# Conditioned transformer block with stick-breaking attention, causal pooling and gated feed-forward

A Trainium2 kernel in Tile, and a series of changes to it. Each change is traced through the code, then its result is given.

The kernel normalises and modulates the tokens and projects them chunk by chunk into queries, keys, values and pooling inputs, with each fp32 operand split into a high and a low part for the tensor engine. In the attention loop `weights_step` forms scores in PSUM and two sigmoids of them, `scan_step` multiplies up the remaining stick on the vector engine, `turn_step` transposes the weights, and `values_step` accumulates the outputs. The second half of the projections runs between attention steps through the generator `fill`, and `run_small` issues the pooling work one operation at a time. The mix and a gated feed-forward follow. Every tile belongs to a tag with a fixed number of slots; Tile orders the accesses and lets a first write wait until an earlier tile of its tag is released.

## The inputs

The reference program's inputs, by name, type and shape:

~~~text
x: float32 [1, 2048, 1024]
c: float32 [1, 1024]
w_cond: float32 [1, 1024, 6144]
b_cond: float32 [1, 6144]
g_mix_pre: float32 [1, 1024]
g_mix_post: float32 [1, 1024]
w_in: float32 [1, 1024, 2048]
w_pool: float32 [1, 4, 128, 128]
pool_scale: float32 [1, 512]
w_out: float32 [1, 1024, 1024]
g_ffn_pre: float32 [1, 1024]
g_ffn_post: float32 [1, 1024]
w_gate: float32 [1, 1024, 2816]
w_up: float32 [1, 1024, 2816]
w_down: float32 [1, 2816, 1024]
~~~

## The kernel

This version passes the check below. Parts that the changes do not touch are left out, as marked.

~~~python
import itertools
from contextlib import ExitStack
import concourse.bass as bass
import concourse.tile as tile
from concourse import mybir
from concourse.masks import make_identity
from concourse._compat import with_exitstack
F32 = mybir.dt.float32
F32R = mybir.dt.float32r
AF = mybir.ActivationFunctionType
ALU = mybir.AluOpType
ET = mybir.EngineType
PSUM = bass.MemoryType.PSUM
DRAM = bass.MemoryType.DRAM
P = 128
S = 2048
D = 1024
KC = D // P
HK = KC // 2
HEADS = 8
DH = 64
SBW = 512
NG = 4
DFF = 2816
NF = DFF // P
TB = 512
NTB = S // TB
NT = S // P
EPS = 1e-6
NEG = -1e30
LAG = 2
OFF = 7
PRB = 6
FT = {"sr": 4, "p1": 1, "u2": 2, "u3": 2, "u4": 1, "cu": 2, "s": 6, "gs": 3, "tr": 4, "gf": 1}
PAIRS, HELD = 6, 4
RB = PAIRS - 1
LOAD_AT = (-20, -8)
SPLIT_AT = ((-14, -11, -8, -5), (-8, -6, -4, -2))
@with_exitstack
def block_kernel(ctx, tc, x, c, w_cond, b_cond, g_mix_pre, g_mix_post, w_in, w_pool,
# ... lines 41 to 46 left out
    w_pool = w_pool[0]
    def raw(ap):
        return ap.bitcast(F32)
    def split(hi, lo, src, low=nc.vector):
        nc.scalar.copy(hi, src)
        low.tensor_tensor(lo, src, raw(hi), ALU.subtract)
    def rows(w):
        return w.rearrange("(kc p) n -> p kc n", p=P)
    def mm3(ps, terms, first=True, last=True):
        n = len(terms)
        for i, ((lh, ll), (rh, rl)) in enumerate(terms):
            nc.tensor.matmul(ps, lh, rh, start=first and i == 0, stop=False)
            nc.tensor.matmul(ps, lh, rl, start=False, stop=False)
            nc.tensor.matmul(ps, ll, rh, start=False, stop=last and i == n - 1)
    def open_pool(stack, name, bufs=1, side=None):
        kw = {"side": side} if side else {}
        return stack.enter_context(tc.tile_pool(name=name, bufs=bufs, reuse_waits="tile", **kw))
    dram = ctx.enter_context(tc.tile_pool(name="dram", bufs=1, space=DRAM))
    const = ctx.enter_context(tc.tile_pool(name="const", bufs=1))
    def dt(name, shape):
        return dram.tile(shape, F32, tag=name, name=name)
# ... lines 68 to 81 left out
    ident = const.tile([P, P], F32, tag="ident", name="ident")
    make_identity(nc, ident)
    mhalf = const.tile([P, 1], F32, tag="mhalf", name="mhalf")
    nc.vector.memset(mhalf, -0.5)
    mods = {n: const.tile([P, KC], F32, tag=n, name=n) for n in ("am", "bm", "af", "bf")}
    fx = None
    def ft(tag, name, shape=(P, TB)):
        return fx.tile(list(shape), F32, tag=tag, bufs=FT[tag], name=name)
    def rstd_of(pool, ss, name):
        v = pool.tile([P, 1], F32, tag="rs_v", bufs=2, name=f"{name}_v")
        nc.vector.tensor_scalar(v, ss, 1.0 / D, EPS, ALU.mult, ALU.add)
        r = pool.tile([P, 1], F32, tag="rs_r", bufs=4, name=f"{name}_r")
        nc.gpsimd.tensor_tensor(r, v, mhalf, ALU.pow)
        return r
    def modulated_t(pool, new_ps, xs, a, b, name):
        for half in range(2):
# ... lines 98 to 101 left out
            h32 = ft("tr", f"{name}_h{half}", (P, 4, P)) if pool is fx else pool.tile([P, 4, P], F32, tag="h32", bufs=4, name=f"{name}_h{half}")
# ... lines 103 to 114 left out
    psp = ctx.enter_context(tc.tile_pool(name="ps1", bufs=2, space=PSUM, reuse_waits="tile"))
# ... lines 116 to 118 left out
    def psum(tag, bufs, name):
        return psp.tile([P, TB], F32, tag=tag, bufs=bufs, name=name)
    turn = [0]
    def mm_ps(name, alone=False):
        turn[0] += 1
        return z_ps(name) if turn[0] % 2 and not alone else mm_only(name)
    def bank_cycle(*tags):
        tags = itertools.cycle(tags)
        return lambda name: psum(next(tags), 1, name)
    z_ps, t_ps, av_ps, mm_only = bank_cycle("z0", "z1", "z2"), bank_cycle("w0", "w1"), bank_cycle("a0", "a1"), bank_cycle("mm")
    ident_r = c1.tile([P, P], F32R, tag="ident_r", name="ident_r")
    nc.vector.tensor_copy(ident_r, ident)
    ones = c1.tile([P, P], F32, tag="ones", name="ones")
    nc.vector.memset(ones, 1.0)
    one = ones[:, 0:1]
    ones_r = c1.tile([P, P], F32R, tag="ones_r", name="ones_r")
    nc.vector.tensor_copy(ones_r, ones)
    neg32 = c1.tile([P, P], F32, tag="neg32", name="neg32")
# ... lines 137 to 139 left out
    neg_r = c1.tile([P, P], F32R, tag="neg_r", name="neg_r")
    nc.vector.tensor_copy(neg_r, neg32)
    rcnt = c1.tile([P, 16], F32, tag="rcnt", name="rcnt")
    for j in range(16):
        nc.gpsimd.memset(rcnt[:, j:j + 1], 1.0 / (j + 1))
    colv = c1.tile([P, 68], F32, tag="colv", name="colv")
    cs = c1.tile([P, KC], F32, tag="cs", name="cs")
    halo = [c1.tile([P, 16], F32, tag=f"halo{g}", name=f"halo{g}") for g in range(NG)]
# ... lines 148 to 158 left out
    c_sb = cond.tile([P, KC], F32, tag="c", bufs=1, name="c_sb")
    nc.sync.dma_start(c_sb, c[0].rearrange("(p kc) -> p kc", p=P))
    vrows = cond.tile([P, P], F32, tag="vrows", bufs=1, name="vrows")
# ... lines 162 to 170 left out
    wc_rows = w_cond.rearrange("(p kc) n -> p kc n", p=P)
    def cond_load(part, kc, wc):
        nc.sync.dma_start(wc, wc_rows[:, kc, part * D:(part + 1) * D])
        return wc
    def cond_step(acc, kc, wc):
        if kc == 0:
            nc.vector.tensor_scalar_mul(acc, wc, cs[:, 0:1])
        else:
            nc.vector.scalar_tensor_tensor(acc, wc, cs[:, kc:kc + 1], acc, ALU.mult, ALU.add)
    def new_wc(name):
        return cond.tile([P, D], F32, tag="wc", bufs=4, name=name)
    def new_acc(part):
        return cond.tile([P, D], F32, tag="acc", bufs=2, name=f"acc{part}")
    def column_part(acc, part, dst):
        ps = t_ps(f"cp{part}")
        for kc in range(KC):
# ... lines 187 to 189 left out
    def plus_one_times(dst, g0):
        nc.vector.scalar_tensor_tensor(dst, dst, 1.0, colv[:, g0:g0 + KC], ALU.add, ALU.mult)
    def gate_part(acc, part, g_post, dst):
        hi, lo = (tokp.tile([P, D], F32R, tag=tag, name=f"gs{part}{tag}") for tag in ("xt", "xs"))
        split(hi, lo, acc)
        g = spare[:, 2 + part // 5]
        nc.sync.dma_start(g, g_post.partition_broadcast(P))
        for _ in range(4):
            yield
        for half in range(2):
            cols = slice(half * TB, (half + 1) * TB)
            ps = z_ps(f"gp{part}_{half}")
            nc.tensor.matmul(ps, ones_r, hi[:, cols], start=True, stop=False)
            nc.tensor.matmul(ps, ones_r, lo[:, cols], start=False, stop=True)
            nc.vector.tensor_tensor(g[:, cols], g[:, cols], ps, ALU.mult)
        nc.sync.dma_start(dst, g)
    last_sum = {}
    def cond_sums(part, acc):
        if part in (2, 5):
            b = cond.tile([1, D], F32, tag="brow", bufs=1, name=f"br{part}")
            nc.sync.dma_start(b, b_cond[0:1, part * D:(part + 1) * D])
        for kc in range(KC):
            wc = cond_load(part, kc, new_wc(f"wc{part}_{kc}") if kc < 6 else spare[:, kc - 6])
            if kc < 6:
                cond_step(acc, kc, wc)
            else:
                nc.scalar.mul(wc, wc, cs[:, kc:kc + 1])
                other = wc if kc == 6 else other
                if kc == 7:
                    nc.gpsimd.tensor_tensor(wc, wc, other, ALU.add)
                    last_sum[part] = wc
            if kc == 0 and part in (2, 5):
                nc.vector.tensor_tensor(acc[0:1, :], acc[0:1, :], b, ALU.add)
            yield
    def cond_end(part, acc):
        yield
        yield
        nc.vector.tensor_tensor(acc, acc, last_sum.pop(part), ALU.add)
        for _ in range(1 if part in (2, 5) else 4):
            yield
        if part in (2, 5):
            yield from gate_part(acc, part, *((g_mix_post, gmd) if part == 2 else (g_ffn_post, gfd)))
        else:
            column_part(acc, part, mods["bf" if part == 3 else "af"])
# ... lines 234 to 247 left out
    def normed_rows(tb, j, xs=None):
        t0 = tb * TB + j * P
        xt = tokp.tile([P, D], F32, tag="xt", name=f"xt{tb}_{j}")
        ss = tokp.tile([P, 1], F32, tag="ss", name=f"ss{tb}_{j}")
        if xs is None:
            xs = tokp.tile([P, D], F32, tag="xs", name=f"xs{tb}_{j}")
            nc.sync.dma_start(xt, xf[t0:t0 + P, :])
            nc.scalar.activation(xs, xt, AF.Square, accum_out=ss)
        else:
            nc.scalar.activation(xt, xs, AF.Square, accum_out=ss)
            xt = xs
        r = rstd_of(tokp, ss, f"x{tb}_{j}")
        if tb == 1:
            return lambda: nc.scalar.mul(xs, xt, r) if j % 2 else nc.vector.tensor_scalar_mul(xs, xt, r)
        nc.vector.tensor_scalar_mul(xs, xt, r)
        return xs
    def tokens(tb, k, cols=slice(0, TB)):
        if tb == 1:
            both = ht[1][k // HK]
            return both[:, 0, k % HK, cols], both[:, 1, k % HK, cols]
        return ht[tb][0][:, k, cols], ht[tb][1][:, k, cols]
    def new_tokens(tb):
        pool = {0: ha, 2: hb, 3: ha}[tb]
        ht[tb] = (pool.tile([P, KC, TB], F32R, tag="hi", name=f"hth{tb}"),
                  pool.tile([P, KC, TB], F32R, tag="lo", name=f"htl{tb}"))
    def put_tokens(tb, j, xs):
        hi, lo = ht[tb]
        cols = slice(j * P, (j + 1) * P)
        for kcs, h32 in modulated_t(tokp, t_ps, xs, mods["am"], mods["bm"], f"x{tb}_{j}"):
            eng = nc.gpsimd if kcs.start == 0 else nc.vector
            def low(h=hi[:, kcs, cols], l=lo[:, kcs, cols], src=h32, eng=eng):
                nc.scalar.copy(h, src)
                eng.tensor_tensor(l, src, raw(h), ALU.subtract)
# ... lines 281 to 294 left out
    def store_qk(tb, ps, dst, name):
        pool, tag, bufs = (tokp, "e", 2) if tb < 2 else (wst, "e", 1)
        both = pool.tile([P, 2, TB], F32R, tag=tag, bufs=bufs, name=f"{name}_{tb}")
        split(both[:, 0], both[:, 1], ps)
        nc.sync.dma_start(dst[tb].rearrange("l p t -> p l t"), raw(both))
    def pool_ops(tb, ps, g):
        win = 2 << g
        u = up.tile([P, 16 + TB], F32, tag="u", name=f"u{g}_{tb}")
        m = None
        if tb > 1:
            m = up.tile([P, TB], F32, tag="um", name=f"um{g}_{tb}")
# ... lines 306 to 318 left out
        while step < win:
            cur = up.tile([P, 16 + TB], F32, tag=f"us{n % 2}", name=f"us{g}_{tb}_{step}")
# ... lines 321 to 323 left out
        if m is None:
            m = up.tile([P, TB], F32, tag="um", name=f"um{g}_{tb}")
        def mean():
# ... lines 327 to 331 left out
            if tb == 0:
                first = up.tile([P, 16], F32, tag="uf", name=f"uf{g}")
                nc.vector.tensor_tensor(first[:, 0:win], prev[:, 16:16 + win], rcnt[:, 0:win], ALU.mult)
                nc.vector.tensor_tensor(m[:, 0:win], first[:, 0:win], u[:, 16:16 + win], ALU.subtract)
            nc.sync.dma_start(mtd[tb][4 + g], m)
        yield mean
    small, urgent = [], []
    attending = False
    def run_small():
        if urgent:
            urgent.pop(0)()
        elif small:
            op = next(small[0], None)
            if op is None:
                small.pop(0)
                run_small()
            else:
                op()
    base = {"q": 0, "k": SBW, "u": 3 * SBW}
    def chunk_load(chunk, th, pair=None):
        kind, m = chunk
        nm = f"w{kind}{m}_{th}"
        w32 = wst.tile([P, KC, P], F32, tag="w32", name=f"{nm}_32")
        n0 = base[kind] + m * P
        nc.sync.dma_start(w32, rows(w_in)[:, :, n0:n0 + P])
        return (w32, *(pair or (wsp.tile([P, KC, P], F32R, tag="wh", name=f"{nm}_h"),
                                wsp.tile([P, KC, P], F32R, tag="wl", name=f"{nm}_l"))))
    def chunk_split(c, part):
        ks = slice(2 * part, 2 * part + 2)
        split(c[1][:, ks, :], c[2][:, ks, :], c[0][:, ks, :], nc.gpsimd)
    def pieces(th, chunks, tasks, loaded):
        loaded = dict(enumerate(loaded))
        todo = {}
        for n in {n: 0 for n, _ in tasks if n not in loaded}:
            at = KC * [n for n, _ in tasks].index(n)
            todo.setdefault(at + LOAD_AT[th], []).append((n, None))
            for part in range(4):
                todo.setdefault(at + SPLIT_AT[th][part], []).append((n, part))
        for at in sorted(at for at in todo if at < 0):
            for n, part in todo[at]:
                loaded[n] = chunk_load(chunks[n], th)
        for i, (n, tb) in enumerate(tasks):
            kind, m = chunks[n]
            ps = mm_ps(f"{kind}{m}_{tb}", attending)
            for k in range(KC):
                if k == 0 and th and todo.get(KC * i, [(0, 0)])[0][1] is None:
                    loaded[todo[KC * i][0][0]] = chunk_load(chunks[todo[KC * i][0][0]], th)
                    todo[KC * i].pop(0)
                w = loaded[n]
                mm3(ps, [((w[1][:, k, :], w[2][:, k, :]), tokens(tb, k))],
                    first=k == 0, last=k == KC - 1)
                for c, part in todo.get(KC * i + k, ()):
                    if part is None:
                        loaded[c] = chunk_load(chunks[c], th)
                    else:
                        chunk_split(loaded[c], part)
                if k == KC - 1:
                    take_chunk(chunks[n], tb, ps)
                run_small()
                yield
            if th == 1:
                yield
    def take_chunk(chunk, tb, ps):
        kind, m = chunk
        if kind == "u":
            ops = pool_ops(tb, ps, m)
            urgent.append(next(ops))
            small.append(ops)
        else:
            urgent.append(lambda: store_qk(tb, ps, (qd if kind == "q" else kd)[m], f"{kind}{m}"))
# ... lines 402 to 413 left out
    def store_v(tb, j, ps, pool):
        ve = tokp.tile([P, HEADS, 2, DH], F32R, tag="e", bufs=2, name=f"ve{tb}_{j}")
        split(ve[:, :, 0, :], ve[:, :, 1, :], ps.rearrange("p (h d) -> p h d", d=DH))
        nc.sync.dma_start(vd[tb][j * P:(j + 1) * P], raw(ve.rearrange("p h l d -> p h (l d)")))
    def drain_small():
        while small or urgent:
            run_small()
    def weave(main, sides):
        done = [0] * len(sides)
        for n, _ in enumerate(main):
            for i, (ops, first, every) in enumerate(sides):
                if n >= first + done[i] * every:
                    done[i] += 1
                    next(ops, None)
        for ops, _, _ in sides:
            for _ in ops:
                pass
    chunks = [("q", 0), ("k", 0), ("q", 1), ("u", 0), ("k", 1), ("u", 1), ("q", 2), ("u", 2), ("k", 2),
              ("u", 3), ("q", 3), ("k", 3)]
    early = [hb.tile([P, 4, D], F32, tag=tag, name=f"early_{tag}") for tag in ("hi", "lo")]
# ... lines 434 to 436 left out
    turned = hc.tile([P, KC, TB], F32, tag="hi", name="turned")
    wcs = hc.tile([P, 4, 2, TB], F32, tag="lo", name="wcs")
    loaded = []
    def row_load(tb, j):
        t0 = tb * TB + j * P
        nc.sync.dma_start(early[tb][:, j, :], xf[t0:t0 + P, :])
        return early[tb][:, j, :]
    ready = [row_load(0, j) for j in range(4)]
    for j in range(4):
        normed_rows(0, j, ready[j])
    acc0 = new_acc(0)
    sums = z_ps("am")
    row = cond.tile([1, TB], F32, tag="brow", bufs=1, name="am_row")
    acc1 = cond.tile([P, 2, TB], F32, tag="acc", bufs=2, name="acc1")
    halves = [slice(half * TB, (half + 1) * TB) for half in range(2)]
    def turn_rows(j):
        for half in range(2):
            pt = t_ps(f"x0_{j}_pt{half}")
            for k in range(4):
                nc.tensor.transpose(pt[:, k * P:(k + 1) * P], ready[j][:, (4 * half + k) * P:(4 * half + k + 1) * P], ident)
            dst = turned[:, 4 * half:4 * half + 4, j * P:(j + 1) * P]
            src = pt.rearrange("p (k t) -> p k t", t=P)
            if half:
                nc.scalar.copy(dst, src)
            else:
                nc.vector.tensor_copy(dst, src)
    def sums_load(half, pair):
        two = wcs[:, pair]
        nc.sync.dma_start(two, wc_rows[:, 2 * pair:2 * pair + 2, halves[half]])
        wc = cond.tile([P, 2, TB], F32, tag="wc", bufs=4, name=f"wc1_{half}_{pair}")
        nc.sync.dma_start(wc, wc_rows[:, 2 * pair:2 * pair + 2, D + half * TB:D + (half + 1) * TB])
        return two, wc
    def sums_step(half, pair, two, wc):
        for kk in range(2):
            kc = 2 * pair + kk
            cond_step(acc0[:, halves[half]], kc, two[:, kk])
            if not half:
                nc.tensor.matmul(sums[0:1, :], cs[:, kc:kc + 1], wc[:, kk], start=kc == 0, stop=kc == KC - 1)
            elif not kk:
                cond_step(acc1[:, 0], kc, wc[:, kk])
            else:
                nc.scalar.mul(wc[:, kk] if pair else acc1[:, 1], wc[:, kk], cs[:, kc:kc + 1])
                if pair:
                    nc.gpsimd.tensor_tensor(acc1[:, 1], acc1[:, 1], wc[:, kk], ALU.add)
    def sums_end(half):
        ks = slice(4 * half, 4 * half + 4)
        if not half:
            nc.scalar.copy(row, sums[0:1, :])
        else:
            nc.vector.tensor_tensor(acc1[:, 0], acc1[:, 0], acc1[:, 1], ALU.add)
        ps = t_ps(f"am_columns{half}")
        for kc in range(4 * half, 4 * half + 4):
            nc.tensor.matmul(ps[:, KC + kc:KC + kc + 1], acc0[:, kc * P:(kc + 1) * P], ones[:, 0:1], start=True, stop=True)
        for kc in range(4 * half, 4 * half + 4):
            cols = slice(kc % 4 * P, (kc % 4 + 1) * P)
            if half:
                nc.tensor.matmul(ps[:, kc:kc + 1], acc1[:, 0, cols], ones[:, 0:1], start=True, stop=True)
            else:
                nc.tensor.matmul(ps[:, kc:kc + 1], row[0:1, cols], ones[0:1, 0:1], start=True, stop=True)
        am, bm = mods["am"][:, ks], mods["bm"][:, ks]
        nc.vector.tensor_tensor(bm, ps[:, KC + 4 * half:KC + 4 * half + 4], colv[:, ks], ALU.add)
        nc.vector.tensor_tensor(am, ps[:, ks], colv[:, KC + 4 * half:KC + 4 * half + 4], ALU.add)
        nc.vector.scalar_tensor_tensor(am, am, 1.0, colv[:, 48 + 4 * half:52 + 4 * half], ALU.add, ALU.mult)
    def modulate(tb, kc, src):
        hi, lo = tokens(tb, kc)
        a, b = mods["am"][:, kc:kc + 1], mods["bm"][:, kc:kc + 1]
        h32 = tokp.tile([P, TB], F32, tag="h32", bufs=4, name=f"h{tb}_{kc}")
        nc.scalar.activation(hi, src, AF.Identity, bias=b, scale=a)
        nc.vector.tensor_scalar(h32, src, a, b, ALU.mult, ALU.add)
        (nc.gpsimd, nc.vector)[kc % 2].tensor_tensor(lo, h32, raw(hi), ALU.subtract)
    def modulate0(*ks):
        for kc in ks:
            modulate(0, kc, turned[:, kc, :])
    def turn1(kc):
        pt = t_ps(f"x1_{kc}")
        for j in range(4):
            nc.tensor.transpose(pt[:, j * P:(j + 1) * P], early1[j][:, kc * P:(kc + 1) * P], ident)
        modulate(1, kc, pt)
    first_ps = {}
    first_banks = {(0, 0): mm_only, (0, 1): av_ps, (1, 1): av_ps}
    def first_products(n, tb, *ks):
        if (n, tb) not in first_ps:
            first_ps[n, tb] = first_banks.get((n, tb), z_ps)(f"first{n}_{tb}")
        ps = first_ps[n, tb]
        for k in ks:
            mm3(ps, [((loaded[n][1][:, k, :], loaded[n][2][:, k, :]), tokens(tb, k))], first=k == 0, last=k == KC - 1)
        if ks[-1] == KC - 1:
            take_chunk(chunks[n], tb, ps)
    coming = [sums_load(0, pair) for pair in range(4)]
    for pair in range(4):
        turn_rows(pair)
        sums_step(0, pair, *coming[pair])
# ... lines 529 to 531 left out
    loaded.append(chunk_load(chunks[2], 0, [tokp.tile([P, KC, P], F32R, tag="xs", name=f"third{n}") for n in "hl"]))
    coming += [sums_load(1, pair) for pair in range(2, 4)]
    ht[1] = [hb.tile([P, 2, HK, TB], F32R, tag="hi", name="ht1a")]
    chunk_split(loaded[0], 0)
    chunk_split(loaded[0], 1)
    sums_end(0)
    chunk_split(loaded[0], 2)
    chunk_split(loaded[0], 3)
    modulate0(0, 1)
    first_products(0, 0, 0, 1)
# ... lines 542 to 549 left out
    chunk_split(loaded[1], 3)
    for scale in scales:
        scale()
    sums_step(1, 0, *coming[0])
    first_products(1, 0, 2, 3)
    turn1(0)
    turn1(1)
    chunk_split(loaded[2], 0)
    chunk_split(loaded[2], 1)
    sums_step(1, 1, *coming[1])
    first_products(2, 0, 0, 1)
    turn1(2)
# ... lines 562 to 575 left out
    ht[1].append(hc.tile([P, 2, HK, TB], F32R, tag="lo", name="ht1b"))
    loaded.append(chunk_load(chunks[3], 0, [tokp.tile([P, KC, P], F32R, tag="xt", name=f"fourth{n}") for n in "hl"]))
# ... lines 578 to 583 left out
    spare = hc.tile([P, 4, D], F32, tag="hi", name="spare")
    rest = rest_of_cond()
    for n in range(3):
        for ks in ((4, 5), (6, 7)):
# ... lines 588 to 590 left out
            if n < 2:
                chunk_split(loaded[3], 2 * n + ks[0] // 6)
    tasks = [(n, tb) for n in range(3, len(chunks)) for tb in range(2)]
    wvs = []
    def v_weight_ops():
        condst.close()
        pool = open_pool(pro, "wv", bufs=2, side="right")
        wvs.extend((pool, pool.tile([P, KC, SBW], F32R, tag="wvh", bufs=1, name="wvh"),
                    pool.tile([P, KC, SBW], F32R, tag="wvl", bufs=1, name="wvl")))
        for j in range(4):
            cols = slice(j * P, (j + 1) * P)
            w32 = spare[:, j].rearrange("p (k n) -> p k n", k=KC)
            nc.sync.dma_start(w32, rows(w_in)[:, :, 2 * SBW + j * P:2 * SBW + (j + 1) * P])
            yield
            for part in range(4):
                ks = slice(2 * part, 2 * part + 2)
                split(wvs[1][:, ks, cols], wvs[2][:, ks, cols], w32[:, ks, :])
                yield
    weave(pieces(0, chunks, tasks, loaded),
          [(rest, 0, 2.9), (v_weight_ops(), 104, 1.9)])
    drain_small()
    def pool_map_ops():
        pool = wvs[0]
        p32 = spare[:, 0].rearrange("p (k n) -> p k n", k=KC)
        nc.sync.dma_start(p32[:, 0:NG], w_pool.rearrange("g p n -> p g n"))
        yield
        for g in range(NG):
            wp.append([pool.tile([P, P], F32R, tag=f"wp{n}{g}", bufs=1, name=f"wp{n}{g}") for n in "hl"])
            pt = t_ps(f"wpt{g}")
            nc.tensor.transpose(pt[:, 0:P], p32[:, g], ident)
            nc.vector.tensor_scalar_mul(p32[:, g], pt[:, 0:P], colv[:, 64 + g:65 + g])
            yield
            split(*wp[g], p32[:, g])
            yield
    def out_weight_ops():
        w32 = hc.tile([P, KC, TB], F32, tag="hi", name="wo32")
        parts = hc.tile([P, 2, 4, TB], F32R, tag="lo", name="wo_parts")
        jobs = [(k, half) for k in (4, 5, 6, 7, 0, 1, 2, 3) for half in range(2)]
        def load(i):
            k, half = jobs[i]
            nc.sync.dma_start(w32[:, i % KC], w_out[k * P:(k + 1) * P, half * TB:(half + 1) * TB])
        def store(i):
            k, half = jobs[i]
            for l in range(2):
                nc.sync.dma_start(wod[k][l][:, half * TB:(half + 1) * TB], raw(parts[:, l, i % 4]))
        for i in range(4):
            load(i)
        for _ in range(4):
            yield
        pss = {}
        for i in range(len(jobs) + 1):
            if i < len(jobs):
                split(parts[:, 0, i % 4], parts[:, 1, i % 4], w32[:, i % KC], (nc.gpsimd, nc.vector)[i % 2])
                if jobs[i][0] < 4:
# ... lines 645 to 668 left out
    def block_loads(h, tb):
        hp, j = h // 2, h % 2
        r = slice(j * DH, (j + 1) * DH)
        kt = qkp.tile([P, TB], F32R, tag="kt", bufs=6, name=f"kt{h}_{tb}")
        vt = att.tile([P, 4, P], F32R, tag="vt", bufs=6, name=f"vt{h}_{tb}")
        kv[h, tb] = kt, vt
        qt = qkp.tile([P, 2, TB], F32R, tag="qt", name=f"qt{h}_{tb}")
        for l in range(2):
            half = slice(l * DH, (l + 1) * DH)
            nc.sync.dma_start(raw(qt[half]), qd[hp][tb][:, r, :].rearrange("l d t -> d l t"))
            nc.sync.dma_start(raw(kt[half]), kd[hp][tb][l, r, :])
        nc.sync.dma_start(raw(vt), vd[tb][:, h, :].rearrange("(b p) e -> p b e", p=P))
        return qt
    qts, carries, avs, wss = {}, {}, {}, {}
    scans = []
    def weights_step(u, i):
        h, tb, sc = u
        diag = sc == tb
        kt, qt = kv[h, sc][0], qts[h, tb]
        L = (i + 1) * P if diag else TB
        nm = f"{h}_{tb}_{sc}_{i}"
        z = z_ps(f"z{nm}")
        keys = kt[:, 0:L]
        nc.tensor.matmul(z[:, 0:L], qt[:, 0, i * P:(i + 1) * P], keys, start=True, stop=False)
        nc.tensor.matmul(z[:, 0:L], qt[:, 1, i * P:(i + 1) * P], keys, start=False, stop=not diag)
        if diag:
            nc.tensor.matmul(z[:, i * P:L], ident_r, neg_r, start=False, stop=True)
        sg = att.tile([P, TB], F32, tag="sg", bufs=5, name=f"sg{nm}")
        nc.scalar.activation(sg[:, 0:L], z[:, 0:L], AF.Sigmoid, scale=0.125)
        pr = att.tile([P, TB + 1], F32, tag="pr", bufs=PRB, name=f"pr{nm}")
        nc.scalar.activation(pr[:, 0:L], z[:, 0:L], AF.Sigmoid, scale=-0.125)
        scans.append((u, i, pr, sg, L, nm))
    def scan_step(u, i, pr, sg, L, nm):
        diag = u[1] == u[2]
        carry = carries.pop(i, None)
        if carry is None:
            nc.gpsimd.memset(pr[:, L:L + 1], 1.0)
        else:
            nc.gpsimd.tensor_copy(pr[:, L:L + 1], carry)
        nc.vector.tensor_tensor_scan(pr[:, 0:L][:, ::-1], pr[:, 0:L][:, ::-1], sg[:, 0:L],
                                     one if carry is None else carry, ALU.mult, ALU.bypass)
        if u[2]:
            carries[i] = att.tile([P, 1], F32, tag=f"carry{i}", bufs=2, name=f"carry{nm}")
            nc.gpsimd.tensor_copy(carries[i], pr[:, 0:1])
        w = att.tile([P, TB], F32, tag="w", bufs=OFF + 4, name=f"w{nm}")
        nc.gpsimd.tensor_tensor(w[:, 0:L], sg[:, 0:L], pr[:, 1:L + 1], ALU.mult)
        wss.setdefault(u, []).append(w)
    def turn_step(u, b):
        h, tb, sc = u
        i0 = b if sc == tb else 0
        lo0 = i0 * P
        nm = f"{h}_{tb}_{sc}_{b}"
        wt = t_ps(f"wt{nm}")
        for i in range(i0, 4):
            nc.tensor.transpose(wt[:, i * P:(i + 1) * P], wss[u][i][:, b * P:(b + 1) * P], ident)
        wh = att.tile([P, TB], F32R, tag="wth", bufs=4, name=f"wth{nm}")
        wl = att.tile([P, TB], F32R, tag="wtl", bufs=4, name=f"wtl{nm}")
        split(wh[:, lo0:], wl[:, lo0:], wt[:, lo0:])
        return wh, wl, lo0
    def values_step(u, b, wh, wl, lo0):
        h, tb, sc = u
        hp, j = h // 2, h % 2
        first = sc == tb and b == 0
        last = sc == 0 and b == 3
        if first:
            avs[h, tb] = av_ps(f"av{h}_{tb}")
        av = avs[h, tb]
        vb = kv[h, sc][1][:, b, :]
        nc.tensor.matmul(av[:, lo0:], vb, wh[:, lo0:], start=first, stop=False)
        nc.tensor.matmul(av[:, lo0:], vb, wl[:, lo0:], start=False, stop=last)
        if last:
            end = (h, tb) == (HEADS - 1, NTB - 1)
            o1 = (up if end else wsp).tile([P, TB], F32, tag="um" if end else "o1", bufs=1, name=f"o1_{h}_{tb}")
            nc.scalar.copy(o1, av)
            for part, dst in enumerate((mtd, mld)):
                (nc.scalar if end else nc.sync).dma_start(dst[tb][hp, j * DH:(j + 1) * DH, :], o1[part * DH:(part + 1) * DH])
    def unit_loads(u):
        h, tb, sc = u
        if sc == tb:
            qts[h, tb] = block_loads(h, tb)
    chunks = []
    for hp in range(4):
        chunks += [("q", hp), ("k", hp)]
        chunks += [("u", g) for g in {1: (0, 1), 3: (2, 3)}.get(hp, ())]
    def fillers():
        yield from pieces(1, chunks, tasks, [first_filler])
        while small or urgent:
            run_small()
            yield
# ... lines 758 to 760 left out
    N_PIECES = 9 * 2 * len(chunks) + 10
# ... lines 762 to 764 left out
    HB_FREE = N_PIECES - 10 - 18 + 1
    END = 78
    START = 34
    for _ in range(START):
        next(fill)
    taken = START
    attending = True
    z_ps, t_ps, av_ps, mm_only = bank_cycle(*('z0', 'z1')), bank_cycle(*('w0', 'w1', 'z2')), bank_cycle(*('a0', 'a1')), bank_cycle(*('mm',))
    steps = [(u, i) for u in units for i in range(4)]
    def wo_load():
        nonlocal wo_next
        for l in range(2):
            nc.sync.dma_start(raw(wo[wo_next][l]), wod[wo_next][l])
        wo_next += 1
    SEQUENCE = [sb * NT // 2 + half * 4 + i for sb in range(2) for i in range(4) for half in range(2)]
    mixed = {}
    f_ps = bank_cycle("z0", "z1", "z2", "mm", "w0", "w1", "a0", "a1")
    def mix_load(T):
        tb, cols = T // 4, slice((T % 4) * P, (T % 4 + 1) * P)
        m32 = (wst if T in SEQUENCE[:2] else op0).tile([P, KC, P], F32, tag="w32", name=f"m32_{T}")
        nc.sync.dma_start(m32, mtd[tb][:, :, cols].rearrange("k p t -> p k t"))
        if T in SEQUENCE[:2]:
            if not l32s:
                both = wst.tile([P, 2, TB], F32R, tag="e", bufs=1, name="l32s")
                l32s.extend(raw(both[:, n]).rearrange("p (k t) -> p k t", k=HK) for n in range(2))
            l32 = l32s.pop(0)
        else:
            l32 = wsp.tile([P, HK, P], F32, tag="o1", bufs=1, name=f"l32_{T}")
        nc.sync.dma_start(l32, mld[tb][:, :, cols].rearrange("k p t -> p k t"))
        return T, m32, l32
    def mix_add(T, m32, l32):
        nc.gpsimd.tensor_tensor(m32[:, 0:HK], m32[:, 0:HK], l32, ALU.add)
        return T, m32
    def mix_split(T, m32):
        mh = wsp.tile([P, KC, P], F32R, tag="wh", name=f"mh_{T}")
        ml = wsp.tile([P, KC, P], F32R, tag="wl", name=f"ml_{T}")
# ... lines 801 to 814 left out
    FIRST_LOADS = (len(steps) - 14, len(steps) - 10)
    FIRST_SPLITS = (len(steps) - 3, len(steps) + 2)
    FIRST_ADDS = (len(steps) - 6, len(steps) - 1)
    PER_STEP = 3
    firsts, products, l32s = [], [], []
    def mix_pieces(count):
        while products and count:
            if next(products[0], 0) == 0:
                products.pop(0)
            else:
                count -= 1
    waiting = []
    spent = 0.0
    for n in range(len(steps) + OFF):
        if n < len(steps):
            u, i = steps[n]
            if i == 0:
                unit_loads(u)
            weights_step(u, i)
            spent += 2.5 if u[1] == u[2] else 4.0
        if len(scans) > 1 or n >= len(steps) and scans:
            scan_step(*scans.pop(0))
        if len(waiting) > LAG:
            values_step(*waiting.pop(0))
        if n >= OFF:
            u, b = steps[n - OFF]
            waiting.append((u, b, *turn_step(u, b)))
        goal = START + (N_PIECES - START) * spent / (4 * sum(area[:END]))
        while fill is not None and taken < goal:
# ... lines 844 to 846 left out
        for pool, here in ((hb, not wo and taken >= HB_FREE), (ha, len(wo) == 4 and fill is None)):
            if here:
                hi, lo = (pool.tile([P, 4, D], F32R, tag=tag, name=f"wo_{pool.name}{tag}")
# ... lines 850 to 859 left out
        if n >= len(steps):
            mix_pieces(PER_STEP)
    for a in waiting:
        values_step(*a)
        mix_pieces(PER_STEP)
# ... lines 865 to 868 left out
    SBT = S // 2
    NTS = SBT // P
    HF = NF // 2
    used = [0]
    def operand(name):
        used[0] += 1
        pool = fx if fx is not None and used[0] % (RB + 1) == 0 else ring
        return [pool.tile([P, TB], F32R, tag=f"w{n}", bufs=1 if pool is fx else RB, name=f"{name}_{n}") for n in "hl"]
    def new_ops(pool, sb, names):
        return {n: (pool.tile([P, HK, TB], F32R, tag=f"{n}h", bufs=1, name=f"{n}h{sb}"),
                    pool.tile([P, HK, TB], F32R, tag=f"{n}l", bufs=1, name=f"{n}l{sb}")) for n in names}
    EARLY = ("b11", "b21", "t2", "t3")
    LATE = ("t1", "t4", "b22")
    def put(ops, n, cols, src, low=nc.vector):
        split(ops[n][0][:, :, cols], ops[n][1][:, :, cols], src, low)
    h2st = ExitStack()
# ... lines 885 to 888 left out
    gm = op.tile([P, D], F32, tag="gm", bufs=1, name="gm")
    nc.sync.dma_start(gm, gmd)
    def after_mix(T):
        pss = mixed.pop(T)
        xt = op.tile([P, D], F32, tag="xt", name=f"xr{T}")
        nc.sync.dma_start(xt, xf[T * P:(T + 1) * P, :])
        ss = op.tile([P, 2], F32, tag="ss", name=f"mss{T}")
        x1 = op.tile([P, D], F32, tag="x1", name=f"x1_{T}")
# ... lines 897 to 905 left out
        s2 = op.tile([P, 1], F32, tag="s2", name=f"s2_{T}")
# ... lines 907 to 911 left out
    held_rows = {}
    def put_h2(T, xs, pool=None):
        i, second = T % NTS % HK, T % NTS >= HK
        cols = slice(i * P, (i + 1) * P)
# ... lines 916 to 936 left out
    class Step:
        def __init__(self, pairs, split, mm, take=()):
            self.pairs, self.split, self.mm, self.take, self.ahead = pairs, split, mm, list(take), []
    def quarters(w32):
        return [w32[:, i, k:k + HK, :].rearrange("p k n -> p (k n)") for i in (0, 1) for k in (0, HK)]
    def matrix(kind, src, sb, j, take):
# ... lines 943 to 945 left out
        def load():
            pool = ring if kind == "g" else fx
            st["w32"] = w32 = pool.tile([P, 2, KC, P], F32, tag="w32", bufs=1, name=f"{name}_32")
            for i, f in enumerate((j, j + HF)):
                (nc.scalar if turn_back else nc.sync).dma_start(w32[:, i], rows(src)[:, :, f * P:(f + 1) * P])
            st["a11"], st["a12"], st["s1"], st["a22"] = quarters(w32)
        def s3():
            st["s3"] = ft("sr", f"{name}_s3")
            nc.gpsimd.tensor_tensor(st["s3"], st["a11"], st["s1"], ALU.subtract)
        def s1():
            nc.gpsimd.tensor_tensor(st["s1"], st["s1"], st["a22"], ALU.add)
        def s2():
            st["s2"] = ft("sr", f"{name}_s2")
            nc.gpsimd.tensor_tensor(st["s2"], st["s1"], st["a11"], ALU.subtract)
        def s4():
            st["s4"] = ft("sr", f"{name}_s4")
            nc.gpsimd.tensor_tensor(st["s4"], st["a12"], st["s2"], ALU.subtract)
        def plus(tag, ps, rest):
            t = ft("tr" if turn_back else tag, f"{tag}{name}")
            nc.vector.tensor_tensor(t, ps, rest, ALU.add)
            return t
        def take_p1(ps):
            st["p1"] = ft("tr" if turn_back else "cu" if sb == j == 0 and kind == "u" else "p1", f"p1{name}")
            nc.scalar.copy(st["p1"], ps)
        def take_p6(ps):
            st["u2"] = plus("u2", ps, st["p1"])
        def take_p7(ps):
            st["u3"] = plus("u3", ps, st["u2"])
        def take_p5(ps):
            take(1, 1, ps, st["u3"])
            st["u4"] = plus("u4", ps, st["u2"])
        def step(w, t, after):
            def split_w():
                h, l = operand(f"{name}_{w}")
                split(h, l, st[w])
                st[w + "r"] = [x.rearrange("p (k n) -> p k n", k=HK) for x in (h, l)]
            def mm():
                st["ps"] = ps = f_ps(f"{t}_{name}")
                (wh, wl), (th, tl) = st[w + "r"], ops[t]
# ... lines 985 to 1000 left out
    def gate_up(sb, j):
        ss = {}
        def take_gate(i, tb, ps, rest):
            s = ss[i, tb] = ft("s", f"s{sb}_{j}_{i}{tb}")
            nc.vector.tensor_tensor(s, ps, rest, ALU.add)
            nc.scalar.activation(s, s, AF.Silu)
        def keep(n, s):
            nc.sync.dma_start(ga[sb][n][:, j, :], s)
        def take_up(i, tb, ps, rest):
            s = ss[i, tb]
            u = ft("cu", f"cu{sb}_{j}_{i}{tb}")
# ... lines 1012 to 1038 left out
    def down_sums(j):
        st = []
        def load():
            for i, n0 in ((j, 0), (j, TB), (j + HF, 0), (j + HF, TB)):
                st.append(ft("tr", f"wd{i}_{n0}"))
                nc.sync.dma_start(st[-1], w_down[i * P:(i + 1) * P, n0:n0 + TB])
            st.append(combine(nc.gpsimd, *st))
        def one():
            n, t = next(st[4])
            nc.sync.dma_start(td[n][:, j, :], t)
# ... lines 1049 to 1061 left out
        def load():
            if len(raw) < len(todo):
                n, i = todo[len(raw)]
                t = ft(slots[len(raw) % len(slots)], f"{n}{i}_raw", (P, HK, P))
                nc.sync.dma_start(t, lated[n][i] if n in lated else h2d[HK + i][:, HK:KC, :])
                raw.append(t)
# ... lines 1068 to 1092 left out
    def down(sb, dn):
# ... lines 1094 to 1097 left out
        def start():
            st["gf"] = gf = ft("gf", f"gf{sb}", (P, D))
            nc.sync.dma_start(gf, gfd)
            st["ss"] = dn().tile([P, NTS, 2], F32, tag="fss", bufs=1, name=f"fss{sb}")
            for n in ("v", "u"):
                st[n] = [ft(slots.pop(0), f"y{sb}_{n}{i}") for i in range(HK)]
        def add_block(ps, i, j, g, w):
            cols = slice(i * P, (i + 1) * P)
            mm3(ps, [((g[0][:, cols], g[1][:, cols]), w)], first=j == 0, last=j == HF - 1)
        def phase(n, a, b, parts, held=0):
# ... lines 1108 to 1112 left out
            QF = 3 if n == "p1" else 4
            def chunk(j):
                name = f"{sb}{n}_{j}"
                def load_g():
                    m = min(QF, HF - j)
                    t = (ring, fx)[len(quads) % 2].tile([P, 4, TB], F32, tag="w32", bufs=1, name=f"g{name}")
# ... lines 1119 to 1121 left out
                def load_w():
                    ph["w", j] = t = ft("tr", f"w{name}")
                    nc.sync.dma_start(t, src[:, j, :])
                def split_gw():
                    pairs = []
                    for kind, s in (("g", ph["gq", j // QF][:, j % QF, :]), ("w", ph["w", j])):
                        if j >= HF - held:
                            pair = [dn().tile([P, TB], F32R, tag=f"{kind}k{l}", bufs=held, name=f"{kind}{name}{l}") for l in "hl"]
# ... lines 1130 to 1133 left out
                    ph[j] = pairs
                def mm():
                    if j == 0:
                        ph["ps"] = [f_ps(f"dn{sb}{n}_{i}") for i in range(HK)]
# ... lines 1138 to 1151 left out
            if held:
                def tail(i):
                    def mm():
                        for j in range(HF - held, HF):
                            add_block(ph["ps"][i], i, j, *ph[j])
# ... lines 1157 to 1160 left out
            return r
        def add(t, ps, rest):
            nc.vector.tensor_tensor(t, ps, rest, ALU.add)
        def half_done(t, row, half, junk, eng=nc.gpsimd):
            nc.scalar.activation(junk, t, AF.Square, accum_out=st["ss"][:, row, half:half + 1])
            eng.tensor_tensor(t, t, st["gf"][:, half * TB:(half + 1) * TB], ALU.mult)
        def row_tile(tag, kind, row):
            if not sb:
                return ft(tag, f"{kind}{sb}_{row}{tag}")
            return dn().tile([P, TB], F32, tag=f"{kind}{tag}", bufs=NTS, name=f"{kind}{sb}_{row}{tag}")
        def fetch(row):
            st["x1", row] = [row_tile(tag, "x1b", row) for tag in ("cu", "s")]
            for half, t in enumerate(st["x1", row]):
                nc.sync.dma_start(t, x1d[sb * NTS + row][:, half * TB:(half + 1) * TB])
            if not sb:
                st["c", row] = c = ft("gs", f"cr{row}")
                nc.sync.dma_start(c, f0d[row])
        def norm(row):
            r = st["ss"][:, row, 0:1]
            nc.vector.tensor_tensor(r, r, st["ss"][:, row, 1:2], ALU.add)
            nc.vector.tensor_scalar(r, r, 1.0 / D, EPS, ALU.mult, ALU.add)
            nc.gpsimd.tensor_tensor(r, r, mhalf, ALU.pow)
        def finish(row, c):
            r = st["ss"][:, row, 0:1]
            T = sb * NTS + row
            x1 = st["x1", row]
            for half in (1, 0):
# ... lines 1188 to 1192 left out
                nc.sync.dma_start(of[T * P:(T + 1) * P, half * TB:(half + 1) * TB], c[half])
        def first_half(row, ps, rest):
            c = st["c", row] = row_tile("gs", "c", row)
            add(c, ps, rest)
        def first_half_done(row, ps):
            c = st["c", row]
            half_done(c, row, int(row >= HK), ps)
# ... lines 1200 to 1209 left out
        def p6(i, ps):
            add(st["u"][i], ps, st["u"][i])
        def p7(i, ps):
            add(st["v"][i], ps, st["u"][i])
        def p5(i, ps):
            first_half(HK + i, ps, st["v"][i])
# ... lines 1216 to 1220 left out
        def p4(i, ps):
            add(st["v"][i], ps, st["v"][i])
# ... lines 1223 to 1226 left out
        def p3_done(i, ps):
            half_done(st["u"][i], i, 1, ps, nc.vector if sb and i == HK - 1 else nc.gpsimd)
# ... lines 1229 to 1246 left out
    def halves():
        def switch():
# ... lines 1249 to 1251 left out
            ops = new_ops(open_pool(h2st, "ops1"), 1, EARLY + LATE)
        def last():
            h2st.close()
            pools[1] = open_pool(dnst, "dn1")
# ... lines 1256 to 1323 left out
_INS = ["x", "c", "w_cond", "b_cond", "g_mix_pre", "g_mix_post", "w_in", "w_pool", "pool_scale",
        "w_out", "g_ffn_pre", "g_ffn_post", "w_gate", "w_up", "w_down"]
_OUT = ((1, S, D), "float32")
def kernel(**inputs):
# ... lines 1328 to 1332 left out
    for name in _INS:
        a = _np.ascontiguousarray(inputs[name])
        arrays[f"in_{name}_dram"] = a
        args.append(nc.dram_tensor(f"in_{name}_dram", a.shape, mybir.dt.from_np(a.dtype), kind="ExternalInput").ap())
    o = nc.dram_tensor("out_0_dram", _OUT[0], F32, kind="ExternalOutput").ap()
# ... lines 1338 to 1342 left out
~~~

## The check

Each version is built for the chip and then run in the instruction-level simulator with its race detector on. The run must end, and the outputs must be finite and agree with the reference within bounds. A version can fail by a data race (a PSUM bank conflict among them), a semaphore race, a deadlock, NaN or inf, wrong values, a read of memory that it has not written, or a refusal by the build. The simulator fills memory that was never written with NaN and refuses most reads of bytes that still belong to an earlier tile. Tile gives a tile its slot at its first write; tiles of one tag take their slots in the order in which the code first writes them, while other ready work may be reordered; a deadlock over slots is found when the kernel is built.

## Change 1, to the kernel above

~~~diff
--- before.py
+++ after.py
@@ -705,7 +705,7 @@
             nc.gpsimd.memset(pr[:, L:L + 1], 1.0)
         else:
             nc.gpsimd.tensor_copy(pr[:, L:L + 1], carry)
-        nc.vector.tensor_tensor_scan(pr[:, 0:L][:, ::-1], pr[:, 0:L][:, ::-1], sg[:, 0:L],
+        nc.vector.tensor_tensor_scan(pr[:, 0:L][:, ::-1], pr[:, 0:L][:, ::-1], idle[:, 0:L],
                                      one if carry is None else carry, ALU.mult, ALU.bypass)
         if u[2]:
             carries[i] = att.tile([P, 1], F32, tag=f"carry{i}", bufs=2, name=f"carry{nm}")
@@ -749,7 +749,7 @@
     chunks = []
     for hp in range(4):
         chunks += [("q", hp), ("k", hp)]
-        chunks += [("u", g) for g in {1: (0, 1), 3: (2, 3)}.get(hp, ())]
+        chunks += [("u", g) for g in {1: (3,), 2: (2,), 3: (1, 0)}.get(hp, ())]
     def fillers():
         yield from pieces(1, chunks, tasks, [first_filler])
         while small or urgent:
@@ -769,7 +769,9 @@
         next(fill)
     taken = START
     attending = True
-    z_ps, t_ps, av_ps, mm_only = bank_cycle(*('z0', 'z1')), bank_cycle(*('w0', 'w1', 'z2')), bank_cycle(*('a0', 'a1')), bank_cycle(*('mm',))
+    idle = psum("z2", 1, "idle")
+    nc.vector.memset(idle, 0.0)
+    z_ps, t_ps, av_ps, mm_only = bank_cycle(*('z0', 'z1')), bank_cycle(*('w0', 'w1', 'a1')), bank_cycle(*('a0',)), bank_cycle(*('mm',))
     steps = [(u, i) for u in units for i in range(4)]
     def wo_load():
         nonlocal wo_next
@@ -826,6 +828,8 @@
     waiting = []
     spent = 0.0
     for n in range(len(steps) + OFF):
+        if len(waiting) > LAG:
+            values_step(*waiting.pop(0))
         if n < len(steps):
             u, i = steps[n]
             if i == 0:
@@ -834,8 +838,6 @@
             spent += 2.5 if u[1] == u[2] else 4.0
         if len(scans) > 1 or n >= len(steps) and scans:
             scan_step(*scans.pop(0))
-        if len(waiting) > LAG:
-            values_step(*waiting.pop(0))
         if n >= OFF:
             u, b = steps[n - OFF]
             waiting.append((u, b, *turn_step(u, b)))
~~~

The change makes the scan's unused second operand a zeroed PSUM bank, moves `a1` from the `av_ps` cycle to `t_ps`, reorders the second-half `u` chunks, and calls `values_step` at the head of each step. Two things are to be checked: whether one bank `a0` suffices for successive `av` accumulations and their copies to `o1`, and whether nothing else takes `z2` before the last scan has read `idle`.

`carries` is keyed by `i` alone, so the units of one `(h, tb)` follow one another, and `waiting` is a queue from which a step takes one entry. The entry with `last` ends the accumulation and issues `nc.scalar.copy(o1, av)` in the same `values_step` call, with the two stores that release `o1`. The next `av` is first written by a later call. Each release of `a0` stands in the code ahead of the write that needs it, so one bank serves.

`idle` is zeroed in fp32, once any earlier `z2` tile is released. After it `z_ps` turns over `z0` and `z1`, `t_ps` over `w0`, `w1` and `a1`, and `mm_ps` with `attending` set takes `mm`; only `f_ps` still names `z2`. One entry is left in `scans` after the last step. It is issued at `n == len(steps)`, ahead of `mix_pieces(PER_STEP)` in that body, so a later `z2` tile waits for that scan. The scan has one tensor input in PSUM, `pr` being in SBUF, which is all that the PSUM page of the Trainium skill allows a VectorE instruction.

Verdict: it passes the check.

Result: the version passed the check.

## Change 2, on top of change 1

~~~diff
--- before.py
+++ after.py
@@ -387,7 +387,8 @@
                         chunk_split(loaded[c], part)
                 if k == KC - 1:
                     take_chunk(chunks[n], tb, ps)
-                run_small()
+                if urgent or not th or k % 2:
+                    run_small()
                 yield
             if th == 1:
                 yield
@@ -749,7 +750,7 @@
     chunks = []
     for hp in range(4):
         chunks += [("q", hp), ("k", hp)]
-        chunks += [("u", g) for g in {1: (3,), 2: (2,), 3: (1, 0)}.get(hp, ())]
+        chunks += [("u", g) for g in {1: (0, 1), 3: (2, 3)}.get(hp, ())]
     def fillers():
         yield from pieces(1, chunks, tasks, [first_filler])
         while small or urgent:
~~~

The change restores the earlier order of the second-half `u` chunks and, in that half, calls `run_small` only on odd `k` unless `urgent` holds work. Two things are to be checked: whether each `pool_ops` sequence can finish with its `u`, `um` and `us` slots when the next one starts, and whether `fillers` empties `small`, storing every `mtd` block, before the mix reads it.

A second-half task has eight values of `k`. At `k == KC - 1` `take_chunk` fills `urgent`, and that call of `run_small` serves it. Odd `k` therefore leaves 1, 3 and 5 for `small`: three operations a task. A window `win = 2 << g` is doubled up in `g + 1` passes and closed by `mean`: three operations for `u` 1, four for `u` 2.

The last two chunks are `u` 2 and `u` 3, so the first task of `u` 2 is followed by another `u` task. At its `k` of 7 the three passes are issued and `mean` still lies in `small`. The new first operation writes its own `um` tile, made early because `tb > 1`. `um` has one slot (`bufs=1` at `o1`), kept until `mean` stores `m`. That `mean` is issued on GpSimd behind work that waits for ScalarE instructions queued behind the waiting write, and `tc.manual_schedule` keeps both engines in the written order. The write needs the slot, the slot needs `mean`, and `mean` stands behind the write.

`fillers` would empty `small` in `while small or urgent:`, but the circle closes before that loop.

Verdict: it deadlocks.

Result: the version deadlocked.

~~~text
DeadlockException: Deadlock detected!
Tile wo_hahi_11072 (needed by I-11074, InstDMACopy from kernel.py::780) is waiting for a slot of tag 'hi' of pool 'ha' (bufs=1); all of that tag's slots are held by hth3_2155.
Tile wo_halo_11073 (needed by I-11075, InstDMACopy from kernel.py::780) is waiting for a slot of tag 'lo' of pool 'ha' (bufs=1); all of that tag's slots are held by htl3_2156.
Tile kt7_2_10525 (needed by I-10529, InstDMACopy from kernel.py::680) is waiting for a slot of tag 'kt' of pool 'qk' (bufs=6); all of that tag's slots are held by kt6_0_9121, kt6_1_9229, kt6_2_9441, kt6_3_9768, kt7_0_10206, kt7_1_10311.
[cut]
~~~

## Change 3, to the kernel above

~~~diff
--- before.py
+++ after.py
@@ -30,7 +30,7 @@
 NEG = -1e30
 LAG = 2
 OFF = 7
-PRB = 6
+ZB, WB = 3, 2
 FT = {"sr": 4, "p1": 1, "u2": 2, "u3": 2, "u4": 1, "cu": 2, "s": 6, "gs": 3, "tr": 4, "gf": 1}
 PAIRS, HELD = 6, 4
 RB = PAIRS - 1
@@ -121,11 +121,10 @@
     turn = [0]
     def mm_ps(name, alone=False):
         turn[0] += 1
-        return z_ps(name) if turn[0] % 2 and not alone else mm_only(name)
-    def bank_cycle(*tags):
-        tags = itertools.cycle(tags)
-        return lambda name: psum(next(tags), 1, name)
-    z_ps, t_ps, av_ps, mm_only = bank_cycle("z0", "z1", "z2"), bank_cycle("w0", "w1"), bank_cycle("a0", "a1"), bank_cycle("mm")
+        return z_ps(name) if turn[0] % 2 and not alone else psum("mm", 1, name)
+    z_ps = lambda name: psum("z", ZB, name)
+    t_ps = lambda name: psum("wt", WB, name)
+    av_ps = lambda name: psum("av", 2, name)
     ident_r = c1.tile([P, P], F32R, tag="ident_r", name="ident_r")
     nc.vector.tensor_copy(ident_r, ident)
     ones = c1.tile([P, P], F32, tag="ones", name="ones")
@@ -513,10 +512,10 @@
             nc.tensor.transpose(pt[:, j * P:(j + 1) * P], early1[j][:, kc * P:(kc + 1) * P], ident)
         modulate(1, kc, pt)
     first_ps = {}
-    first_banks = {(0, 0): mm_only, (0, 1): av_ps, (1, 1): av_ps}
+    first_banks = {(0, 0): ("mm", 1), (0, 1): ("av", 2), (1, 1): ("av", 2)}
     def first_products(n, tb, *ks):
         if (n, tb) not in first_ps:
-            first_ps[n, tb] = first_banks.get((n, tb), z_ps)(f"first{n}_{tb}")
+            first_ps[n, tb] = psum(*first_banks.get((n, tb), ("z", ZB)), f"first{n}_{tb}")
         ps = first_ps[n, tb]
         for k in ks:
             mm3(ps, [((loaded[n][1][:, k, :], loaded[n][2][:, k, :]), tokens(tb, k))], first=k == 0, last=k == KC - 1)
@@ -679,7 +678,7 @@
             nc.sync.dma_start(raw(kt[half]), kd[hp][tb][l, r, :])
         nc.sync.dma_start(raw(vt), vd[tb][:, h, :].rearrange("(b p) e -> p b e", p=P))
         return qt
-    qts, carries, avs, wss = {}, {}, {}, {}
+    qts, prevs, avs, wss = {}, {}, {}, {}
     scans = []
     def weights_step(u, i):
         h, tb, sc = u
@@ -695,23 +694,20 @@
             nc.tensor.matmul(z[:, i * P:L], ident_r, neg_r, start=False, stop=True)
         sg = att.tile([P, TB], F32, tag="sg", bufs=5, name=f"sg{nm}")
         nc.scalar.activation(sg[:, 0:L], z[:, 0:L], AF.Sigmoid, scale=0.125)
-        pr = att.tile([P, TB + 1], F32, tag="pr", bufs=PRB, name=f"pr{nm}")
-        nc.scalar.activation(pr[:, 0:L], z[:, 0:L], AF.Sigmoid, scale=-0.125)
-        scans.append((u, i, pr, sg, L, nm))
-    def scan_step(u, i, pr, sg, L, nm):
+        nc.scalar.activation(z[:, 0:L], z[:, 0:L], AF.Sigmoid, scale=-0.125)
+        scans.append((u, i, z, sg, L, nm))
+    def scan_step(u, i, z, sg, L, nm):
         diag = u[1] == u[2]
-        carry = carries.pop(i, None)
-        if carry is None:
+        pr = att.tile([P, TB + 1], F32, tag="pr", bufs=6, name=f"pr{nm}")
+        if diag:
             nc.gpsimd.memset(pr[:, L:L + 1], 1.0)
         else:
-            nc.gpsimd.tensor_copy(pr[:, L:L + 1], carry)
-        nc.vector.tensor_tensor_scan(pr[:, 0:L][:, ::-1], pr[:, 0:L][:, ::-1], sg[:, 0:L],
-                                     one if carry is None else carry, ALU.mult, ALU.bypass)
-        if u[2]:
-            carries[i] = att.tile([P, 1], F32, tag=f"carry{i}", bufs=2, name=f"carry{nm}")
-            nc.gpsimd.tensor_copy(carries[i], pr[:, 0:1])
+            nc.gpsimd.tensor_copy(pr[:, L:L + 1], prevs[i][:, 0:1])
+        nc.vector.tensor_tensor_scan(pr[:, 0:L][:, ::-1], z[:, 0:L][:, ::-1], sg[:, 0:L],
+                                     one if diag else prevs[i][:, 0:1], ALU.mult, ALU.bypass)
         w = att.tile([P, TB], F32, tag="w", bufs=OFF + 4, name=f"w{nm}")
         nc.gpsimd.tensor_tensor(w[:, 0:L], sg[:, 0:L], pr[:, 1:L + 1], ALU.mult)
+        prevs[i] = pr
         wss.setdefault(u, []).append(w)
     def turn_step(u, b):
         h, tb, sc = u
@@ -769,7 +765,6 @@
         next(fill)
     taken = START
     attending = True
-    z_ps, t_ps, av_ps, mm_only = bank_cycle(*('z0', 'z1')), bank_cycle(*('w0', 'w1', 'z2')), bank_cycle(*('a0', 'a1')), bank_cycle(*('mm',))
     steps = [(u, i) for u in units for i in range(4)]
     def wo_load():
         nonlocal wo_next
@@ -778,7 +773,8 @@
         wo_next += 1
     SEQUENCE = [sb * NT // 2 + half * 4 + i for sb in range(2) for i in range(4) for half in range(2)]
     mixed = {}
-    f_ps = bank_cycle("z0", "z1", "z2", "mm", "w0", "w1", "a0", "a1")
+    banks = itertools.cycle([("z", ZB)] * ZB + [("mm", 1)] + [("wt", WB)] * WB + [("av", 2)] * 2)
+    f_ps = lambda name: psum(*next(banks), name)
     def mix_load(T):
         tb, cols = T // 4, slice((T % 4) * P, (T % 4 + 1) * P)
         m32 = (wst if T in SEQUENCE[:2] else op0).tile([P, KC, P], F32, tag="w32", name=f"m32_{T}")
@@ -826,6 +822,8 @@
     waiting = []
     spent = 0.0
     for n in range(len(steps) + OFF):
+        if len(waiting) > LAG:
+            values_step(*waiting.pop(0))
         if n < len(steps):
             u, i = steps[n]
             if i == 0:
@@ -834,8 +832,6 @@
             spent += 2.5 if u[1] == u[2] else 4.0
         if len(scans) > 1 or n >= len(steps) and scans:
             scan_step(*scans.pop(0))
-        if len(waiting) > LAG:
-            values_step(*waiting.pop(0))
         if n >= OFF:
             u, b = steps[n - OFF]
             waiting.append((u, b, *turn_step(u, b)))
~~~

The change replaces fixed PSUM bank cycles by tags with several slots, keeps the second sigmoid in `z` for the scan to read, takes carries from the previous `pr`, and calls `values_step` earlier. Two things are to be checked: whether every `prevs[i]` still holds its slot among six `pr` tiles when read, and whether the `z`, `wt` and `av` slots free up in first-write order without a cycle.

A unit has four steps, so scan `n` reads column 0 of the `pr` tile of scan `n - 4` through `prevs[i]`; a `diag` scan starts from `one` and reads none. With six slots, scan `n + 6` is the first whose write can need tile `n` to be released. The last readers of tile `n` are its own `w` product and scan `n + 4`, both ahead of that write in the code. The column is intact when it is read.

`z` has three slots: the scan that ends tile `n` is issued in loop `n + 1`, and the slot is wanted in loop `n + 3`. A `wt` tile is emptied by `split` inside its own `turn_step`, and an `av` tile by the copy to `o1` in the call with `last`. `waiting` never exceeds three entries against four `wth` and four `wtl` slots. Every release precedes the write that needs it, so no circle forms. The tags take 3 + 1 + 2 + 2 = 8 banks, which is what the PSUM page of the Trainium skill gives, and `z` is the scan's only PSUM tensor.

Verdict: it passes the check.

Result: the version passed the check.

## Change 4, on top of change 1

~~~diff
--- before.py
+++ after.py
@@ -335,12 +335,13 @@
                 nc.vector.tensor_tensor(m[:, 0:win], first[:, 0:win], u[:, 16:16 + win], ALU.subtract)
             nc.sync.dma_start(mtd[tb][4 + g], m)
         yield mean
-    small, urgent = [], []
+    small, urgent, paces = [], [], [0]
     attending = False
     def run_small():
+        paces[0] += 1
         if urgent:
             urgent.pop(0)()
-        elif small:
+        elif small and (not attending or paces[0] % 2):
             op = next(small[0], None)
             if op is None:
                 small.pop(0)
~~~

The change counts calls of `run_small` in `paces` and, while `attending` is set, advances the queue `small` only on odd counts. Two things are to be checked: whether a `pool_ops` sequence left unfinished when the next starts can still obtain and release its `u`, `um` and `us` slots, and whether `small` is emptied within the filler steps taken, so that every `mtd` block is stored before its load.

Each task calls `run_small` once for each of its eight `k`, and at `k == KC - 1` the call goes to the operation that `take_chunk` has just put into `urgent`. Between the first operation of one `u` task and that of the next task lie seven calls, with seven consecutive values of `paces[0]`. Three or four of them are odd. Chunk `u` 3 has `win` 16: four doubling passes and `mean`, five operations.

`HB_FREE` frees `hb` only when two tasks are left, so the `tb` 2 tasks are spread over the chunks, and with `u` 3 well before the end its second task follows its first. Its first operation is issued while `mean` for `tb` 2 is still in `small`. For `tb > 1` that operation needs an `um` tile; the tag has one slot (`bufs=1` at `o1`), held until `mean` stores `m`. `mean` is issued on GpSimd only behind work that waits for ScalarE instructions queued behind this write, on in-order queues. The write waits for the slot, the slot for `mean`, and `mean` for the write.

`small` would be emptied by the loop in `fillers`; the build never reaches a schedule that far.

Verdict: it deadlocks.

Result: the version deadlocked.

~~~text
DeadlockException: Deadlock detected!
Tile wo_hahi_10896 (needed by I-10898, InstDMACopy from kernel.py::780) is waiting for a slot of tag 'hi' of pool 'ha' (bufs=1); all of that tag's slots are held by hth3_2155.
Tile wo_halo_10897 (needed by I-10899, InstDMACopy from kernel.py::780) is waiting for a slot of tag 'lo' of pool 'ha' (bufs=1); all of that tag's slots are held by htl3_2156.
Tile wo_hbhi_9892 (needed by I-9894, InstDMACopy from kernel.py::780) is waiting for a slot of tag 'hi' of pool 'hb' (bufs=1); all of that tag's slots are held by hth2_1858.
Tile wo_hblo_9893 (needed by I-9895, InstDMACopy from kernel.py::780) is waiting for a slot of tag 'lo' of pool 'hb' (bufs=1); all of that tag's slots are held by htl2_1859.
[cut]
~~~

## Change 5, on top of change 1

~~~diff
--- before.py
+++ after.py
@@ -33,6 +33,7 @@
 PRB = 6
 FT = {"sr": 4, "p1": 1, "u2": 2, "u3": 2, "u4": 1, "cu": 2, "s": 6, "gs": 3, "tr": 4, "gf": 1}
 PAIRS, HELD = 6, 4
+HELD_AT = (20, 12)
 RB = PAIRS - 1
 LOAD_AT = (-20, -8)
 SPLIT_AT = ((-14, -11, -8, -5), (-8, -6, -4, -2))
@@ -204,12 +205,16 @@
             nc.vector.tensor_tensor(g[:, cols], g[:, cols], ps, ALU.mult)
         nc.sync.dma_start(dst, g)
     last_sum = {}
+    ahead_wc, coming_wc = [(part, kc) for part in (2, 3, 4, 5) for kc in range(KC)], []
     def cond_sums(part, acc):
         if part in (2, 5):
             b = cond.tile([1, D], F32, tag="brow", bufs=1, name=f"br{part}")
             nc.sync.dma_start(b, b_cond[0:1, part * D:(part + 1) * D])
         for kc in range(KC):
-            wc = cond_load(part, kc, new_wc(f"wc{part}_{kc}") if kc < 6 else spare[:, kc - 6])
+            while ahead_wc and len(coming_wc) <= 4:
+                p, k = ahead_wc.pop(0)
+                coming_wc.append(cond_load(p, k, new_wc(f"wc{p}_{k}") if k < 6 else spare[:, k - 6]))
+            wc = coming_wc.pop(0)
             if kc < 6:
                 cond_step(acc, kc, wc)
             else:
@@ -335,12 +340,13 @@
                 nc.vector.tensor_tensor(m[:, 0:win], first[:, 0:win], u[:, 16:16 + win], ALU.subtract)
             nc.sync.dma_start(mtd[tb][4 + g], m)
         yield mean
-    small, urgent = [], []
+    small, urgent, paces = [], [], [0]
     attending = False
     def run_small():
+        paces[0] += 1
         if urgent:
             urgent.pop(0)()
-        elif small:
+        elif small and (not attending or paces[0] % 2):
             op = next(small[0], None)
             if op is None:
                 small.pop(0)
@@ -700,16 +706,14 @@
         scans.append((u, i, pr, sg, L, nm))
     def scan_step(u, i, pr, sg, L, nm):
         diag = u[1] == u[2]
-        carry = carries.pop(i, None)
+        carry = None if diag else carries[i]
         if carry is None:
             nc.gpsimd.memset(pr[:, L:L + 1], 1.0)
         else:
             nc.gpsimd.tensor_copy(pr[:, L:L + 1], carry)
         nc.vector.tensor_tensor_scan(pr[:, 0:L][:, ::-1], pr[:, 0:L][:, ::-1], idle[:, 0:L],
                                      one if carry is None else carry, ALU.mult, ALU.bypass)
-        if u[2]:
-            carries[i] = att.tile([P, 1], F32, tag=f"carry{i}", bufs=2, name=f"carry{nm}")
-            nc.gpsimd.tensor_copy(carries[i], pr[:, 0:1])
+        carries[i] = pr[:, 0:1]
         w = att.tile([P, TB], F32, tag="w", bufs=OFF + 4, name=f"w{nm}")
         nc.gpsimd.tensor_tensor(w[:, 0:L], sg[:, 0:L], pr[:, 1:L + 1], ALU.mult)
         wss.setdefault(u, []).append(w)
~~~

The change issues `wc` loads ahead through `coming_wc`, halves the pace at which `run_small` advances `small` while attending, and makes `carries[i]` a view of `pr` instead of a copied tile. Two things are to be checked: whether `pr` with `PRB` slots keeps each carry column intact until the scan four steps later has read it, and whether each `last_sum` in `spare` is read before a load ahead replaces it.

`weights_step` writes `pr` of step `n` in loop `n`, and scan `n + 4` is issued in loop `n + 5`, after the sigmoid of step `n + 5`. Tiles `n` to `n + 5` are live together: six, equal to `PRB`. The slot is reused only after that scan, which stands ahead of step `n + 6` in the code, so each carry column stays intact.

`coming_wc` holds at most five loads. With four `wc` slots the fifth waits for the current `cond_step`, which needs only the first load, so no circle arises there. `spare` is one tile that stays allocated; its order against `last_sum` concerns values, which are compared only after a build.

What decides is `run_small`. Seven calls lie between the first operations of the two `u` 3 tasks, and at most four have odd `paces[0]`; `win` 16 needs four passes and `mean`, five. The second task's first operation needs the single `um` slot (`bufs=1` at `o1`), held until `mean` of the first stores `m`. That `mean` is still in `small` and is issued on GpSimd behind work that waits for ScalarE instructions queued behind the waiting write, on in-order queues. Write, slot and `mean` wait in a circle.

Verdict: it deadlocks.

Result: the version deadlocked.

~~~text
DeadlockException: Deadlock detected!
Tile wo_hahi_10534 (needed by I-10536, InstDMACopy from kernel.py::783) is waiting for a slot of tag 'hi' of pool 'ha' (bufs=1); all of that tag's slots are held by hth3_2155.
Tile wo_halo_10535 (needed by I-10537, InstDMACopy from kernel.py::783) is waiting for a slot of tag 'lo' of pool 'ha' (bufs=1); all of that tag's slots are held by htl3_2156.
Tile wo_hbhi_9574 (needed by I-9576, InstDMACopy from kernel.py::783) is waiting for a slot of tag 'hi' of pool 'hb' (bufs=1); all of that tag's slots are held by hth2_1858.
Tile wo_hblo_9575 (needed by I-9577, InstDMACopy from kernel.py::783) is waiting for a slot of tag 'lo' of pool 'hb' (bufs=1); all of that tag's slots are held by htl2_1859.
[cut]
~~~
